# A change to a kernel

A Trainium2 kernel in raw Bass for eight cores. Each change is traced through the code before it is run; then its result is given, and at the end why.

## The inputs

From the reference program:

~~~python
D_MODEL = 1024
BATCH = 8
SEQ = 2048
DEPTH = 1
RET_HEADS = 4
RET_DK = 64
RET_DV = 128
RET_CHUNK = 128
RET_ROPE_BASE = 10000.0
SWA_HEADS = 8
SWA_KV_HEADS = 2
SWA_HEAD_DIM = 64
SWA_GROUP = SWA_HEADS // SWA_KV_HEADS
WINDOW = 128
SWA_BLOCK = WINDOW
NUM_BUCKETS = 32
MAX_DISTANCE = 128
RET_QK = RET_HEADS * RET_DK
RET_V = RET_HEADS * RET_DV
SWA_Q = SWA_HEADS * SWA_HEAD_DIM
SWA_KV = SWA_KV_HEADS * SWA_HEAD_DIM
D_MIX = RET_V + SWA_Q
SPLIT_SIZES = (RET_QK, RET_QK, RET_V, RET_V, SWA_Q, SWA_KV, SWA_KV, SWA_Q)
D_IN = sum(SPLIT_SIZES)
NORM_EPS = 1e-6
GN_EPS = 1e-5
NEG_INF = -1e30
def setup_inputs(seed: int = 0) -> dict:
    key = jax.random.key(seed)
    ks = jax.random.split(key, 9)
    f32 = jnp.float32
    x = jax.random.normal(ks[0], (BATCH, SEQ, D_MODEL), f32)
    norm_w = 1.0 + 0.02 * jax.random.normal(ks[1], (D_MODEL,), f32)
    w_in = jax.random.normal(ks[2], (D_MODEL, D_IN), f32) * D_MODEL ** -0.5
    ret_norm_w = 1.0 + 0.02 * jax.random.normal(ks[3], (RET_V,), f32)
    q_norm_w = 1.0 + 0.02 * jax.random.normal(ks[4], (SWA_HEAD_DIM,), f32)
    k_norm_w = 1.0 + 0.02 * jax.random.normal(ks[5], (SWA_HEAD_DIM,), f32)
    sinks = 0.5 * jax.random.normal(ks[6], (SWA_HEADS,), f32)
    rel_bias = 0.1 * jax.random.normal(ks[7], (NUM_BUCKETS, SWA_HEADS), f32)
    w_out = jax.random.normal(ks[8], (D_MIX, D_MODEL), f32) * D_MIX ** -0.5
    return {"x": x, "norm_w": norm_w, "w_in": w_in, "ret_norm_w": ret_norm_w,
            "q_norm_w": q_norm_w, "k_norm_w": k_norm_w, "sinks": sinks,
            "rel_bias": rel_bias, "w_out": w_out}
~~~

## The kernel

This version passes the check below. Parts that the changes do not touch are left out, as marked.

~~~python
import math
from contextlib import ExitStack
import numpy as np
import concourse.bass as bass
import concourse.mybir as mybir
from concourse.bass_utils import run_bass_kernel_spmd
F32 = mybir.dt.float32
BF16 = mybir.dt.bfloat16
AF = mybir.ActivationFunctionType
ALU = mybir.AluOpType
AX = mybir.AxisListType
D_MODEL = 1024
SEQ = 2048
NT = SEQ // 128
D_IN = 2816
# ... lines 16 to 18 left out
C_QK, C_V, C_RG, C_SQ, C_SKV, C_SG = 0, 512, 1024, 1536, 2048, 2304
LEAD = 4
NXS = 4
# ... lines 22 to 36 stand in the diff
    return sum(p[4] // 2 for p in PIECES[:n + 1])
def pieces_of(matrix, c0):
    return [n for n, p in enumerate(PIECES) if p[0] == matrix and p[1] == c0]
# ... lines 40 to 70 left out
def build_nc():
# ... lines 72 to 75 left out
    win_d = din("w_in", [D_MODEL, D_IN])
    wout_d = din("w_out", [D_MODEL, D_MODEL])
# ... lines 78 to 81 left out
    with ExitStack() as es:
        def sb(name, shape, dt=F32):
            return es.enter_context(nc.sbuf_tensor("s_" + name, list(shape), dt))
        def sem(name):
            return es.enter_context(nc.semaphore(name))
        def sems(text):
            return [sem(name) for name in text.split()]
        w_in_bf = sb("w_in_bf", [128, 8, D_IN], BF16)
        w_out_bf = sb("w_out_bf", [128, 8, D_MODEL], BF16)
        par = sb("par", [128, P_N])
# ... lines 92 to 100 left out
        EBc = sb("EBc", [128, 8, 128])
        EBp = sb("EBp", [128, 8, 128])
        st = [sb(f"st{i}", [128, D_MODEL]) for i in range(4)]
        xs = [sb(f"xs{i}", [128, D_MODEL]) for i in range(NXS)]
        xr = [sb(f"xr{i}", [128, D_MODEL]) for i in range(NXR)]
        rt = [sb(f"rt{i}", [128, 512]) for i in range(4)]
        ss = [sb(f"ss{i}", [128, 4]) for i in range(2)]
        xn = [sb(f"xn{i}", [128, D_MODEL], BF16) for i in range(2)]
# ... lines 109 to 133 left out
        bank = [es.enter_context(nc.psum_tensor(f"p_b{i}", [128, 512], F32)) for i in range(8)]
        def bank_bf(i):
            return bank[i][:, :].bitcast(BF16)
        Tst = par[:, P_RB:P_RB + 256].rearrange("p (a e) -> p a e", a=2)
        wslot = [st[0], st[1], st[2], st[3], xr[0], xr[1], xr[2], Pff, gates, ys]
# ... lines 139 to 152 stand in the diff
            return P_V[f] if f < LEAD else B_V
        def b_sq(f):
            return P_SQ[f] if f < LEAD else B_SQ
        def b_skv(f):
            return P_SKV[f] if f < LEAD else B_SKV
        dx = [sem(f"x_in{i}") for i in range(NXS)]
        dxr = [sem(f"x_again{i}") for i in range(NXR)]
        drt = [sem(f"rope_in{i}") for i in range(4)]
        dw = [sem(f"weights_in{i}") for i in range(10)]
        d_xT = [sem(f"xT_in{i}") for i in range(2)]
        d_qkT = [sem(f"qkT_in{i}") for i in range(2)]
        d_qnT = [sem(f"qnT_in{i}") for i in range(2)]
        d_mTr, d_mTs = sems("mT_ret mT_swa")
        d_par, d_ohb = sems("par_in ohb_in")
        d_out = [sem(f"out{i}") for i in range(2 * NXR)]
# ... lines 168 to 176 stand in the diff
            "dve_ag dve_y dve_den dve_rec dve_ms dve_ot dve_qkw dve_mt dve_kwq dve_EBc dve_EBp dve_cast")
        g_set, g_xn, g_qkr, g_p, g_mr, g_gs, g_cast = sems(
            "pool_set pool_xn pool_qkr pool_P pool_mr pool_gs pool_cast")
        def rot_view(table):
            return table.rearrange("p (h d) -> p h d", h=8).unsqueeze(2).to_broadcast([128, 8, 2, 32])
# ... lines 182 to 191 stand in the diff
            else:
                engine.wait_ge(d_qkT[t % 2], 16 * ((t - LEAD) // 2 + 1))
        def wait_qnT(engine, t):
            if t < LEAD:
                engine.wait_ge(a_qnT, t + 1)
            else:
                engine.wait_ge(d_qnT[t % 2], 16 * ((t - LEAD) // 2 + 1))
        def cast_operands(n, k):
            matrix, c0, cols, first, _ = PIECES[n]
            c = first + k
            out = (w_out_bf if matrix else w_in_bf)[:, c, c0:c0 + cols]
            scale = P_RW if matrix else P_NW
            return out, wslot[piece_slot(n)][:, k * cols:(k + 1) * cols], par[:, scale + c:scale + c + 1]
# ... lines 205 to 211 stand in the diff
                    last = max(n for n in range(len(PIECES)) if piece_slot(n) == 4 + t)
                    sp.wait_ge(v_cast, casts_done(last))
                    sp.wait_ge(g_cast, casts_done(last))
                else:
                    sp.wait_ge(d_out[2 * (t % NXR)], 16 * (t // NXR))
                    sp.wait_ge(d_out[2 * (t % NXR) + 1], 16 * (t // NXR))
                sp.dma_start(out=xr[t % NXR][:, :], in_=x_d[t * 128:(t + 1) * 128, :]).then_inc(dxr[t % NXR], 16)
            def load_rot(t):
# ... lines 220 to 241 stand in the diff
            def turn_qk(f):
                sp.wait_ge(g_qkr, 2 * f + 2)
                if f > LEAD:
                    sp.wait_ge(p_pr, f - LEAD)
                sp.dma_start_transpose(out=qkT[f % 5][:, :, :], in_=qkr[f % 5][:, :]).then_inc(d_qkT[f % 2], 16)
            def turn_qn(f):
                sp.wait_ge(v_qn, f + 1)
                sp.wait_ge(v_kn, 2 * f + 2)
                if f > LEAD + 1:
                    sp.wait_ge(p_s, n_scores(f - LEAD))
                sp.dma_start_transpose(out=qknT[f % 6][:, :, :], in_=qkn[f % 2][:, :]).then_inc(d_qnT[f % 2], 16)
            def turn_ret(t):
                sp.wait_ge(g_mr, t + 1)
                if t > 1:
                    sp.wait_ge(p_o, 2 * t - 2)
                sp.dma_start_transpose(out=mT[t % 2][:, 0:4, :], in_=mixed[:, 0:512]).then_inc(d_mTr, 16)
            def turn_swa(t):
                sp.wait_ge(v_ms, 2 * t + 2)
                if t > 1:
                    sp.wait_ge(p_o, 2 * t - 2)
                sp.dma_start_transpose(out=mT[t % 2][:, 4:8, :], in_=mixed[:, 512:1024]).then_inc(d_mTs, 16)
            load_x(0)
# ... lines 264 to 290 stand in the diff
                    turn_swa(t - 1)
                if t + 7 < NT:
                    load_x(t + 7)
                if t + 6 < NT:
                    load_rot(t + 6)
# ... lines 296 to 299 left out
                if f + 2 < NT:
                    turn_x(f + 2)
                if t > 0:
                    store(t - 1, 0)
# ... lines 304 to 309 stand in the diff
            store(NT - 1, 0)
            store(NT - 1, 1)
            for i in range(2 * NXR):
# ... lines 313 to 324 stand in the diff
            def project(t, out, c0, n, done):
                wait_xT(pe, t)
                for c in range(8):
                    if t == 0:
                        last = [m for m in pieces_of(0, c0) if PIECES[m][3] <= c][-1]
                        half = PIECES[last][4] // 2
                        k = c - PIECES[last][3]
                        if k < half:
                            pe.wait_ge(v_cast, casts_done(last) - half + k + 1)
                        if k >= half:
                            pe.wait_ge(g_cast, casts_done(last) - half + k - half + 1)
                    ins = pe.matmul(out[:, 0:n], xT[t % NXT][:, c, :], w_in_bf[:, c, c0:c0 + n],
# ... lines 337 to 396 stand in the diff
            def transpose_qn(f):
                pe.wait_ge(v_qn, f + 1)
                pe.wait_ge(v_kn, 2 * f + 2)
                for p in range(5):
                    ins = pe.transpose(T_QN[f][:, p * 128:(p + 1) * 128], qkn[f % 2][:, p * 128:(p + 1) * 128], ident[:, :])
                ins.then_inc(p_tqn, 1)
# ... lines 403 to 405 left out
                          qknT[t % 6][lo:lo + 64, 0:4, :].rearrange("p h i -> p (h i)"),
                          start=True, stop=True).then_inc(p_s, 1)
# ... lines 408 to 416 stand in the diff
                    pe.wait_ge(v_ot, 2 * t - 2)
                for g in range(2):
# ... lines 419 to 430 left out
                                    start=True, stop=True)
                ins.then_inc(p_ps, 1)
# ... lines 433 to 439 stand in the diff
                    ins = pe.matmul(B_KV[:, p * 256:(p + 1) * 256], qkr[t % 5][:, 256 + p * 128:256 + (p + 1) * 128],
                                    vb[t % 5][:, p * 256:(p + 1) * 256], start=True, stop=True)
# ... lines 442 to 455 left out
            def attend(t):
                pe.wait_ge(g_p, n_scores(t + 1))
                if t + 1 < NT:
# ... lines 459 to 465 stand in the diff
                    for hg in range(4):
                        ins = pe.matmul(out[:, hg, :], Pbf[2 * g][:, hg * 128:(hg + 1) * 128], vext[t % 6][:, g, :],
# ... lines 468 to 472 left out
            def out_proj(t, hf):
# ... lines 474 to 481 left out
                for c in range(8):
                    if t == 0:
                        last = [m for m in pieces_of(1, hf * 512) if PIECES[m][3] <= c][-1]
                        if c % 2 == 0:
                            pe.wait_ge(v_cast, casts_done(last))
                        if c % 2 == 1:
                            pe.wait_ge(g_cast, casts_done(last))
# ... lines 489 to 500 left out
                if i % 64 == 63:
                    ins.then_inc(p_e, 1)
# ... lines 503 to 535 stand in the diff
                ret_scores(t)
                if f < NT:
                    proj_sq(f)
# ... lines 539 to 541 left out
                if f < NT:
                    proj_skv(f)
# ... lines 544 to 548 left out
            out_proj(NT - 1, 0)
            out_proj(NT - 1, 1)
# ... lines 551 to 559 stand in the diff
                act.wait_ge(a_sum, t + 1)
                if t == 0:
                    act.wait_ge(v_set, 2)
                act.activation(ss[t % 2][:, 1:2], ss[t % 2][:, 0:1], AF.Ln, bias=eps6[:, 0:1],
# ... lines 564 to 569 stand in the diff
                act.activation(EBp[:, :, half * 64:(half + 1) * 64].rearrange("p h i -> p i h"),
                               B_E[half][:, :].rearrange("p (i h) -> p i h", h=8), AF.Exp,
                               bias=mtmp[:, 5:6], scale=1.0).then_inc(a_e, 1)
            def copy_v(f):
                act.wait_ge(p_v, f + 1)
                if f > LEAD:
                    act.wait_ge(p_pr, f - LEAD)
                act.activation(vb[f % 5][:, :], b_v(f)[:, :], AF.Copy).then_inc(a_vb, 1)
            def square_q(f):
                act.wait_ge(p_sq, f + 1)
                if f > 0:
                    act.wait_ge(v_redq, f)
                act.activation(sqj[:, 0:512], b_sq(f)[:, :], AF.Square).then_inc(a_sqq, 1)
            def square_k(f):
                act.wait_ge(p_skv, f + 1)
                if f > 0:
                    act.wait_ge(v_redk, f)
                act.activation(sqj[:, 512:640], b_skv(f)[:, 0:128], AF.Square).then_inc(a_sqk, 1)
            def copy_sv(f):
                if f == 0:
                    act.wait_ge(g_set, 8)
                if f > 5:
                    act.wait_ge(p_pv, 2 * (f - 4))
                act.activation(vext[f % 6][:, :, 0:64], b_skv(f)[:, 128:256].rearrange("p (g d) -> p g d", g=2),
                               AF.Copy).then_inc(a_vx, 1)
            def qk_norm(f):
                act.wait_ge(v_redq, f + 1)
                act.wait_ge(v_redk, f + 1)
                act.activation(ssq[f % 5][:, 10:20], ssq[f % 5][:, 0:10], AF.Ln, bias=eps6[:, 0:1],
                               scale=1.0 / 64).then_inc(a_lnq, 1)
                act.wait_ge(a_lnq, f + 1)
                if f > 4:
                    act.wait_ge(v_kn, 2 * f - 8)
                act.activation(ssq[f % 5][:, 20:30], ssq[f % 5][:, 10:20], AF.Exp, scale=-0.5).then_inc(a_rq, 1)
            def copy_qkT(f):
                act.wait_ge(p_tqk, f + 1)
                act.activation(qkT[f][:, :, :], T_QK[f][:, 0:512].rearrange("p (a t) -> p a t", a=4),
                               AF.Copy).then_inc(a_qkT, 1)
            def copy_qnT(f):
                act.wait_ge(p_tqn, f + 1)
                act.activation(qknT[f][:, :, :], T_QN[f][:, 0:640].rearrange("p (a t) -> p a t", a=5),
                               AF.Copy).then_inc(a_qnT, 1)
# ... lines 612 to 621 left out
            def exps(t, which):
                for g in range(2):
# ... lines 624 to 627 left out
                    act.activation(Pf[n % 2], (B_SP if which else B_SC)[g][:, :], AF.Exp, bias=mtmp[:, 6:7],
                                   scale=1.0).then_inc(a_p, 1)
            def gn_norm(t):
                act.wait_ge(v_ag, t + 1)
                b = bmv[t % 2]
                act.activation(b[:, 8:12], b[:, 0:8].rearrange("p (h s) -> p h s", s=2)[:, :, 1], AF.Ln,
                               bias=eps5[:, 0:1], scale=1.0).then_inc(a_lng, 1)
                act.wait_ge(a_lng, t + 1)
                if t > 1:
# ... lines 637 to 666 stand in the diff
                if f < NT:
# ... lines 668 to 673 stand in the diff
                    square_q(f)
                    square_k(f)
                    copy_sv(f)
                gn_norm(t)
                if f < NT:
                    qk_norm(f)
                gate_ret(t)
                gate_swa(t)
        def dve_program(dve):
            def cast(n):
                half = PIECES[n][4] // 2
                dve.wait_ge(dw[piece_slot(n)], 16 * slot_turn(n))
                for k in range(half):
                    out, landed, scale = cast_operands(n, k)
                    dve.tensor_scalar(out, landed, scale, None, ALU.mult, ALU.bypass).then_inc(v_cast, 1)
            def copy_xT(t):
                dve.wait_ge(p_x, t + 1)
                for hf in range(2):
                    dve.tensor_copy(xT[t][:, hf * 4:(hf + 1) * 4, :],
                                    T_X[t][:, hf * 512:(hf + 1) * 512].rearrange("p (c t) -> p c t", c=4)).then_inc(v_xT, 1)
            def rotate(f):
                dve.wait_ge(p_qk, f + 1)
                dve.wait_ge(drt[f % 4], 16 * (f // 4 + 1))
                if f > 0:
                    dve.wait_ge(g_qkr, 2 * f)
                dve.tensor_tensor(halves(t1), halves(b_qk(f)), rot_view(rt[f % 4][:, 0:256]), ALU.mult)
                dve.tensor_tensor(halves(t2), halves(b_qk(f)), rot_view(rt[f % 4][:, 256:512]), ALU.mult).then_inc(v_rot, 1)
            def sum_k(f):
                dve.wait_ge(a_sqk, f + 1)
                if f > 4:
                    dve.wait_ge(a_lnq, f - 4)
                dve.tensor_reduce(ssq[f % 5][:, 8:10], sqj[:, 512:640].rearrange("p (h d) -> p h d", h=2), AX.X,
                                  ALU.add).then_inc(v_redk, 1)
            def sum_q(f):
                dve.wait_ge(a_sqq, f + 1)
                if f > 4:
                    dve.wait_ge(a_lnq, f - 4)
                dve.tensor_reduce(ssq[f % 5][:, 0:8], sqj[:, 0:512].rearrange("p (h d) -> p h d", h=8), AX.X,
                                  ALU.add).then_inc(v_redq, 1)
            def scale_qk(f):
                dve.wait_ge(a_rq, f + 1)
                if 1 < f < LEAD + 2:
                    dve.wait_ge(p_tqn, f - 1)
                if f >= LEAD + 2:
                    wait_qnT(dve, f - 2)
                rrq = ssq[f % 5][:, 20:28].rearrange("p (g h) -> p h g", g=2).unsqueeze(3).to_broadcast([128, 4, 2, 64])
                dve.tensor_tensor(qkn[f % 2][:, 0:512].rearrange("p (h g d) -> p h g d", h=4, g=2),
                                  b_sq(f)[:, :].rearrange("p (g h d) -> p h g d", g=2, h=4), rrq, ALU.mult).then_inc(v_qn, 1)
                if f == 0:
                    dve.wait_ge(v_kwq, 2)
                for g in range(2):
                    dve.scalar_tensor_tensor(qkn[f % 2][:, 512 + g * 64:512 + (g + 1) * 64], b_skv(f)[:, g * 64:(g + 1) * 64],
                                             ssq[f % 5][:, 28 + g:29 + g], kwq_bc[:, g * 64:(g + 1) * 64],
                                             ALU.mult, ALU.mult).then_inc(v_kn, 1)
# ... lines 728 to 776 left out
            def denominators(t, g):
                dve.wait_ge(p_pv, 2 * t + g + 1)
                if t == 0:
                    dve.wait_ge(a_es, 1)
# ... lines 781 to 788 left out
            def mix_swa(t, g):
# ... lines 790 to 793 left out
                dve.tensor_tensor(mixed[:, 512 + g * 256:512 + (g + 1) * 256].rearrange("p (h d) -> p h d", h=4),
                                  out[:, :, 0:64], gs2[:, g * 256:(g + 1) * 256].rearrange("p (h d) -> p h d", h=4),
                                  ALU.mult).then_inc(v_ms, 1)
# ... lines 797 to 808 left out
            dve.tensor_tensor(res, rb, rb3[:, :], ALU.subtract).then_inc(v_rbm, 1)
# ... lines 810 to 812 left out
            dve.tensor_tensor(res, res, rbm[:, :], ALU.subtract).then_inc(v_rbm, 1)
# ... lines 814 to 817 left out
            dve.tensor_copy(ident[:, :], par[:, P_ID:P_ID + 128]).then_inc(v_ident, 1)
            qkw = t2[:, 0:64]
            dve.tensor_tensor(qkw, par[:, P_QW:P_QW + 64], par[:, P_KW:P_KW + 64], ALU.mult).then_inc(v_qkw, 1)
            dve.wait_ge(v_qkw, 1)
            dve.tensor_reduce(mtmp[:, 0:1], qkw, AX.X, ALU.max, apply_absolute_value=True).then_inc(v_mt, 1)
            dve.tensor_reduce(mtmp[:, 1:2], par[:, P_SK:P_SK + 8], AX.X, ALU.max).then_inc(v_mt, 1)
            dve.tensor_reduce(mtmp[:, 2:3], par[:, P_RB:P_RB + 256], AX.X, ALU.max).then_inc(v_mt, 1)
            for g in range(2):
                dve.tensor_scalar(kwq_bc[:, g * 64:(g + 1) * 64], qkw, 0.125, None, ALU.mult,
                                  ALU.bypass).then_inc(v_kwq, 1)
            dve.wait_ge(v_mt, 3)
            dve.tensor_scalar(mtmp[:, 5:6], mtmp[:, 2:3], -1.0, None, ALU.mult, ALU.bypass)
            dve.scalar_tensor_tensor(mtmp[:, 3:4], mtmp[:, 0:1], 8.0, mtmp[:, 2:3], ALU.mult, ALU.add).then_inc(v_mt, 1)
# ... lines 831 to 834 left out
            dve.tensor_tensor(mtmp[:, 6:7], mtmp[:, 2:3], mtmp[:, 4:5], ALU.subtract).then_inc(v_mt, 1)
            dve.wait_ge(v_mt, 6)
# ... lines 837 to 884 stand in the diff
                f = t + LEAD
                if f < NT:
                    rotate(f)
                if t == 0:
                    cast(sg[0])
# ... lines 890 to 897 stand in the diff
                if t + 1 < NT:
                    state_bf(t)
                if f < NT:
                    sum_q(f)
                    sum_k(f)
                normalize(t)
                if t > 0:
                    residual(t - 1, 0)
# ... lines 906 to 913 stand in the diff
                denominators(t, 1)
# ... lines 915 to 922 stand in the diff
            def cast(n):
                half = PIECES[n][4] // 2
                pool.wait_ge(dw[piece_slot(n)], 16 * slot_turn(n))
                for k in range(half, 2 * half):
                    out, landed, scale = cast_operands(n, k)
                    pool.tensor_scalar(out, landed, scale, 1.0, ALU.mult, ALU.mult).then_inc(g_cast, 1)
            def scale_x(t):
                pool.wait_ge(a_rs, t + 1)
                pool.tensor_scalar(xn[t % 2][:, :], xs[t % NXS][:, :], ss[t % 2][:, 2:3], 1.0, ALU.mult,
                                   ALU.mult).then_inc(g_xn, 1)
            def rotate(f):
                pool.wait_ge(v_rot, f + 1)
                if f > LEAD:
                    pool.wait_ge(p_kv, f - LEAD)
                a, b, o = halves(t1), halves(t2), halves(qkr[f % 5])
                pool.tensor_tensor(o[:, :, 0, :], a[:, :, 0, :], b[:, :, 1, :], ALU.subtract).then_inc(g_qkr, 1)
                pool.tensor_tensor(o[:, :, 1, :], a[:, :, 1, :], b[:, :, 0, :], ALU.add).then_inc(g_qkr, 1)
            def weigh_scores(t, which):
                EB = EBp if which else EBc
                if t == 0:
                    pool.wait_ge(v_ebc, 1)
                if t == 1 and which:
                    pool.wait_ge(v_ebp, 1)
                if t > 0:
                    pool.wait_ge(p_pv, 2 * t)
                for g in range(2):
                    n = n_scores(t) + 2 * which + g
                    pool.wait_ge(a_p, n + 1)
                    pool.tensor_tensor(Pbf[2 * g + which][:, :], Pf[n % 2],
                                       EB[:, g * 4:(g + 1) * 4, :].rearrange("p h i -> p (h i)"),
                                       ALU.mult).then_inc(g_p, 1)
            def mix_ret(t):
# ... lines 955 to 958 left out
                pool.tensor_tensor(mixed[:, 0:512], ybuf, gate_r, ALU.mult).then_inc(g_mr, 1)
            def gate_den(t, g):
# ... lines 961 to 964 left out
                pool.tensor_tensor(gs2[:, g * 256:(g + 1) * 256].rearrange("p (h d) -> p h d", h=4),
                                   gate_s[:, g * 256:(g + 1) * 256].rearrange("p (h d) -> p h d", h=4),
                                   den[t % 2][:, 8 + g * 4:8 + (g + 1) * 4].unsqueeze(2).to_broadcast([128, 4, 64]),
                                   ALU.mult).then_inc(g_gs, 1)
# ... lines 969 to 971 left out
                pool.memset(vext[i][:, :, :], 1.0).then_inc(g_set, 1)
# ... lines 973 to 1023 stand in the diff
            block.scalar(act_program)
# ... lines 1025 to 1029 left out
def kernel(x, norm_w, w_in, ret_norm_w, q_norm_w, k_norm_w, sinks, rel_bias, w_out):
# ... lines 1031 to 1036 left out
    par = np.concatenate([
        f(norm_w).reshape(8, 128).T, f(ret_norm_w).reshape(4, 128).T, np.ones((128, 4), np.float32),
        row(q_norm_w), row(k_norm_w), row(sinks), row(rel_bias), _CONSTS["ident"], _CONSTS["maskc"]], axis=1)
    shared = {
        "w_in": f(w_in), "w_out": f(w_out), "par": np.ascontiguousarray(par), "rope": _CONSTS["rope"],
# ... lines 1042 to 1047 left out
~~~

## The check

Each version is built for the chip and then run in the instruction-level simulator with its race detector on. The run must end, and the outputs must be finite and agree with the reference within bounds. A version can fail by a data race, a semaphore race, a deadlock, NaN or inf, wrong values, a read of memory that it has not written, or a refusal by the build. The simulator fills memory that was never written with NaN and refuses most reads of bytes that still belong to an earlier tile.

## Change 1, to the kernel above

~~~diff
--- before.py
+++ after.py
@@ -22,15 +22,15 @@
 NXR = 3
 NXT = 7
 P_NW, P_RW, P_QW, P_KW, P_SK, P_RB, P_ID, P_MC, P_N = 0, 8, 16, 80, 144, 152, 408, 536, 664
-W_FRONT = [(0, c0, 512, c, 2) for c0 in (C_QK, C_V, C_SQ) for c in (0, 2, 4, 6)]
-W_FRONT += [(0, C_SKV, 256, c, 4) for c in (0, 4)]
+W_FRONT = [(0, C_SQ, 512, c, 2) for c in (0, 2, 4, 6)] + [(0, C_SKV, 256, c, 4) for c in (0, 4)]
+W_FRONT += [(0, c0, 512, c, 2) for c0 in (C_QK, C_V) for c in (0, 2, 4, 6)]
 W_GATES = [(0, c0, 512, c, 2) for c0 in (C_RG, C_SG) for c in (0, 2, 4, 6)]
 W_OUT = [(1, c0, 512, c, 2) for c0 in (0, 512) for c in (0, 2, 4, 6)]
 PIECES = W_FRONT + W_GATES + W_OUT
 N_FRONT = len(W_FRONT)
-LATE_SLOTS = (0, 1, 2, 3, 5, 6)
+LATE_SLOTS = (4, 5, 6, 0, 1, 2, 3, 4, 5, 6, 0, 1, 2, 3, 0, 1)
 def piece_slot(n):
-    return n % 10 if n < N_FRONT else LATE_SLOTS[(n - N_FRONT) % 6]
+    return n % 10 if n < N_FRONT else LATE_SLOTS[n - N_FRONT]
 def slot_turn(n):
     return sum(piece_slot(m) == piece_slot(n) for m in range(n + 1))
 def casts_done(n):
@@ -139,14 +139,13 @@
         B_QK, B_V, B_SQ, B_SKV, B_RG, B_SG = bank[0], bank[1], bank[0], bank[1], bank[2], bank[3]
         B_SC, B_SP, B_PS = [bank[6], bank[4]], [bank[5], bank[7]], [bank[6], bank[4]]
         B_KV, B_PR, B_O, B_PV = bank[5], bank[4], [bank[7], bank[6]], [bank[5], bank[7]]
-        P_QK = [bank[0], bank[1], bank[2], bank[7]]
-        P_V = [bank[5], bank[6], bank[0], bank[1]]
-        P_SQ = [bank[2], bank[5], bank[6], bank[7]]
-        P_SKV = [bank[0], bank[1], bank[4], bank[3]]
+        P_SQ = [bank[0], bank[1], bank[2], bank[7]]
+        P_SKV = [bank[5], bank[6], bank[3], bank[4]]
+        P_QK, P_V = P_SKV, P_SQ
         B_E = [bank[5], bank[6]]
-        T_X = [bank_bf(i) for i in (3, 4, 3, 4, 0)]
-        T_QK = [bank_bf(i) for i in (3, 4, 3, 4)]
-        T_QN = [bank_bf(i) for i in (2, 5, 6, 7)]
+        T_X = [bank_bf(i) for i in (3, 4, 3, 4, 5, 7)]
+        T_QN = [bank_bf(i) for i in (0, 1, 2, 7)]
+        T_QK = [bank_bf(i) for i in (5, 6, 3, 4)]
         def b_qk(f):
             return P_QK[f] if f < LEAD else B_QK
         def b_v(f):
@@ -168,9 +167,9 @@
         (p_e, p_x, p_qk, p_v, p_sq, p_skv, p_tqk, p_rg, p_sg, p_tqn, p_s, p_ps, p_kv, p_pr, p_pv, p_o) = sems(
             "pe_bias pe_xT pe_qk pe_v pe_sq pe_skv pe_qkT pe_rg pe_sg pe_qnT pe_s pe_ps pe_kv pe_pr pe_pv pe_o")
         (a_sum, a_ln, a_rs, a_vb, a_sqq, a_sqk, a_vx, a_lnq, a_rq, a_qkT, a_gr, a_gs, a_qnT, a_p, a_lng, a_gn,
-         a_e, a_es) = sems(
+         a_e, a_es, a_xn) = sems(
             "act_sum act_ln act_rs act_vb act_sqq act_sqk act_vext act_lnq act_rq act_qkT act_gr act_gs act_qnT "
-            "act_P act_lng act_gn act_E act_esink")
+            "act_P act_lng act_gn act_E act_esink act_xn")
         (v_set, v_ident, v_oh, v_rb, v_rbm, v_xT, v_rot, v_redq, v_redk, v_qn, v_kn, v_sT, v_T, v_Tb, v_bn, v_ag, v_y, v_den,
          v_rec, v_ms, v_ot, v_qkw, v_mt, v_kwq, v_ebc, v_ebp, v_cast) = sems(
             "dve_set dve_ident dve_oh dve_rb dve_rbm dve_xT dve_rot dve_redq dve_redk dve_qn dve_kn dve_sT dve_T dve_Tb dve_bn "
@@ -182,10 +181,15 @@
         def halves(tile):
             return tile[:, :].rearrange("p (h f d) -> p h f d", h=8, f=2)
         def wait_xT(engine, t):
-            if t <= LEAD:
+            if t < LEAD + 2:
                 engine.wait_ge(v_xT, 2 * t + 2)
             else:
-                engine.wait_ge(d_xT[t % 2], 16 * ((t - LEAD - 1) // 2 + 1))
+                engine.wait_ge(d_xT[t % 2], 16 * ((t - LEAD - 2) // 2 + 1))
+        def wait_xn(engine, t):
+            if t < LEAD + 2:
+                engine.wait_ge(a_xn, t + 1)
+            else:
+                engine.wait_ge(g_xn, t - LEAD - 1)
         def wait_qkT(engine, t):
             if t < LEAD:
                 engine.wait_ge(a_qkT, t + 1)
@@ -205,7 +209,7 @@
         def sp_program(sp):
             def load_x(t):
                 if t >= NXS:
-                    sp.wait_ge(g_xn, t - NXS + 1)
+                    wait_xn(sp, t - NXS)
                 sp.dma_start(out=xs[t % NXS][:, :], in_=x_d[t * 128:(t + 1) * 128, :]).then_inc(dx[t % NXS], 16)
             def load_xr(t):
                 if t < NXR:
@@ -220,22 +224,24 @@
                 if t >= 4:
                     sp.wait_ge(v_rot, t - 3)
                 sp.dma_start(out=rt[t % 4][:, :], in_=rope_d[t * 128:(t + 1) * 128, :]).then_inc(drt[t % 4], 16)
+            def load_piece(n):
+                matrix, c0, cols, first, chunks = PIECES[n]
+                before = [m for m in range(n) if piece_slot(m) == piece_slot(n)]
+                if before:
+                    sp.wait_ge(v_cast, casts_done(before[-1]))
+                    sp.wait_ge(g_cast, casts_done(before[-1]))
+                src = (wout_d if matrix else win_d).rearrange("(c p) n -> p c n", p=128)
+                sp.dma_start(out=wslot[piece_slot(n)][:, :].rearrange("p (c n) -> p c n", c=chunks),
+                             in_=src[:, first:first + chunks, c0:c0 + cols]).then_inc(dw[piece_slot(n)], 16)
             def load_w(matrix, c0):
                 for n in pieces_of(matrix, c0):
-                    _, _, cols, first, chunks = PIECES[n]
-                    before = [m for m in range(n) if piece_slot(m) == piece_slot(n)]
-                    if before:
-                        sp.wait_ge(v_cast, casts_done(before[-1]))
-                        sp.wait_ge(g_cast, casts_done(before[-1]))
-                    src = (wout_d if matrix else win_d).rearrange("(c p) n -> p c n", p=128)
-                    sp.dma_start(out=wslot[piece_slot(n)][:, :].rearrange("p (c n) -> p c n", c=chunks),
-                                 in_=src[:, first:first + chunks, c0:c0 + cols]).then_inc(dw[piece_slot(n)], 16)
+                    load_piece(n)
             def store(t, hf):
                 sp.wait_ge(v_ot, 2 * t + hf + 1)
                 sp.dma_start(out=out_d[t * 128:(t + 1) * 128, hf * 512:(hf + 1) * 512],
                              in_=xr[t % NXR][:, hf * 512:(hf + 1) * 512]).then_inc(d_out[2 * (t % NXR) + hf], 16)
             def turn_x(t):
-                sp.wait_ge(g_xn, t + 1)
+                wait_xn(sp, t)
                 if t >= NXT:
                     sp.wait_ge(p_sg, t - NXT + 1)
                 sp.dma_start_transpose(out=xT[t % NXT][:, :, :], in_=xn[t % 2][:, :]).then_inc(d_xT[t % 2], 16)
@@ -264,27 +270,31 @@
             sp.dma_start(out=t1[0:96, 0:264], in_=ohb_d).then_inc(d_ohb, 16)
             sp.dma_start(out=par[:, :], in_=par_d).then_inc(d_par, 16)
             load_x(1)
+            sq, out1 = pieces_of(0, C_SQ), pieces_of(1, 512)
+            load_piece(sq[0])
+            load_piece(sq[1])
+            load_x(2)
+            load_piece(sq[2])
+            load_piece(sq[3])
+            load_x(3)
+            load_w(0, C_SKV)
+            load_rot(0)
+            load_rot(1)
             load_w(0, C_QK)
-            load_rot(0)
-            load_x(2)
-            load_rot(1)
-            load_x(3)
-            load_w(0, C_V)
             load_rot(2)
             load_rot(3)
-            load_w(0, C_SQ)
-            load_w(0, C_SKV)
+            load_w(0, C_V)
             load_x(4)
-            load_rot(4)
             load_w(0, C_RG)
             load_x(5)
             load_w(0, C_SG)
-            turn_x(LEAD + 1)
+            load_rot(4)
             load_x(6)
             load_w(1, 0)
             load_xr(0)
             load_rot(5)
-            load_w(1, 512)
+            load_piece(out1[0])
+            load_piece(out1[1])
             for t in range(NT):
                 f = t + LEAD
                 if t > 0:
@@ -304,6 +314,9 @@
                 turn_ret(t)
                 if f < NT:
                     turn_qn(f)
+                if t == 0:
+                    load_piece(out1[2])
+                    load_piece(out1[3])
                 if t > 0:
                     store(t - 1, 1)
             turn_swa(NT - 1)
@@ -313,12 +326,13 @@
                 sp.wait_ge(d_out[i], 16 * len(range(i // 2, NT, NXR)))
         def pe_program(pe):
             def transpose_x(t):
-                pe.wait_ge(g_xn, t + 1)
+                pe.wait_ge(a_xn, t + 1)
                 if t == 2 or t == 3:
                     pe.wait_ge(v_xT, 2 * (t - 1))
                 if t == LEAD:
-                    pe.wait_ge(v_kn, 2)
-                    pe.wait_ge(a_vx, 1)
+                    pe.wait_ge(a_qkT, 1)
+                if t == LEAD + 1:
+                    pe.wait_ge(a_vb, LEAD)
                 for c in range(8):
                     ins = pe.transpose(T_X[t][:, c * 128:(c + 1) * 128], xn[t % 2][:, c * 128:(c + 1) * 128], ident[:, :])
                 ins.then_inc(p_x, 1)
@@ -337,60 +351,47 @@
                                     start=c == 0, stop=c == 7)
                 ins.then_inc(done, 1)
             def proj_qk(f):
+                if f < LEAD:
+                    pe.wait_ge(v_kn, 2 * f + 2)
+                    pe.wait_ge(a_vx, f + 1)
+                if f == LEAD:
+                    pe.wait_ge(a_vb, 1)
                 if f > LEAD:
                     pe.wait_ge(v_qn, f)
                 project(f, b_qk(f), C_QK, 512, p_qk)
             def proj_v(f):
-                if f < 2:
-                    pe.wait_ge(a_e, 2)
-                if f == 2 or f == 3:
-                    pe.wait_ge(v_rot, f - 1)
+                if f < LEAD:
+                    pe.wait_ge(a_qnT, f + 1)
                 if f == LEAD:
-                    pe.wait_ge(v_kn, 4)
-                    pe.wait_ge(a_vx, 2)
+                    pe.wait_ge(a_vb, 2)
                 if f > LEAD:
                     pe.wait_ge(v_kn, 2 * f)
                     pe.wait_ge(a_vx, f)
                 project(f, b_v(f), C_V, 512, p_v)
             def proj_sq(f):
-                if f == 0:
-                    pe.wait_ge(v_rot, 3)
-                if f == 1 or f == 2:
-                    pe.wait_ge(a_vb, f)
-                if f == 3:
-                    pe.wait_ge(v_rot, 4)
                 if f >= LEAD:
                     pe.wait_ge(v_rot, f + 1)
                 project(f, b_sq(f), C_SQ, 512, p_sq)
             def proj_skv(f):
-                if f == 0 or f == 1:
-                    pe.wait_ge(a_vb, f + 3)
-                if f == 2:
-                    pe.wait_ge(a_qkT, 4)
-                if f == 3:
-                    pe.wait_ge(a_qkT, 3)
+                if f < 2:
+                    pe.wait_ge(a_e, 2)
                 if f >= LEAD:
                     pe.wait_ge(a_vb, f + 1)
                 project(f, b_skv(f), C_SKV, 256, p_skv)
             def proj_rg(t):
                 if t == 0:
-                    pe.wait_ge(a_qnT, 1)
+                    pe.wait_ge(a_vb, 3)
                 if t > 0:
                     pe.wait_ge(a_gr, t)
                 project(t, B_RG, C_RG, 512, p_rg)
             def proj_sg(t):
                 if t == 0:
-                    pe.wait_ge(v_kn, 2 * LEAD)
-                    pe.wait_ge(a_vx, LEAD)
+                    pe.wait_ge(a_qkT, 3)
                 if t > 0:
                     pe.wait_ge(a_gs, t)
                 project(t, B_SG, C_SG, 512, p_sg)
             def transpose_qk(f):
                 pe.wait_ge(g_qkr, 2 * f + 2)
-                if f == 0 or f == 1:
-                    pe.wait_ge(v_xT, 2 * (f + 3))
-                if f == 2 or f == 3:
-                    pe.wait_ge(a_qkT, f - 1)
                 for p in range(4):
                     ins = pe.transpose(T_QK[f][:, p * 128:(p + 1) * 128], qkr[f % 5][:, p * 128:(p + 1) * 128], ident[:, :])
                 ins.then_inc(p_tqk, 1)
@@ -408,9 +409,7 @@
             def scores_cur(t):
                 wait_qnT(pe, t)
                 if t == 0:
-                    pe.wait_ge(a_qnT, 3)
-                    pe.wait_ge(v_kn, 6)
-                    pe.wait_ge(a_vx, 3)
+                    pe.wait_ge(a_qkT, LEAD)
                 if t > 0:
                     pe.wait_ge(v_y, t)
                 if t > 1:
@@ -433,7 +432,7 @@
             def ret_state(t):
                 pe.wait_ge(a_vb, t + 1)
                 if t == 0:
-                    pe.wait_ge(a_qnT, 2)
+                    pe.wait_ge(v_xT, 2 * LEAD + 2)
                 if t > 0:
                     pe.wait_ge(a_p, n_scores(t) + 3)
                 for p in range(2):
@@ -459,7 +458,7 @@
                     pe.wait_ge(v_T, 2 * t + 2)
                 for g in range(2):
                     if g == 1 and t == 0:
-                        pe.wait_ge(a_qnT, LEAD)
+                        pe.wait_ge(v_xT, 2 * LEAD + 4)
                     if g == 1 and t > 0:
                         pe.wait_ge(v_ot, 2 * t - 1)
                     out = B_PV[g][:, 0:260].rearrange("p (h e) -> p h e", h=4)
@@ -503,33 +502,42 @@
             pe.wait_ge(v_ident, 1)
             transpose_x(0)
             transpose_x(1)
+            proj_sq(0)
+            proj_sq(1)
+            transpose_x(2)
+            proj_sq(2)
+            transpose_x(3)
+            proj_skv(0)
+            proj_skv(1)
+            proj_skv(2)
+            proj_sq(3)
+            proj_skv(3)
+            transpose_qn(0)
+            transpose_qn(1)
             proj_qk(0)
+            transpose_qn(2)
             proj_qk(1)
-            transpose_x(2)
+            transpose_qn(3)
             proj_qk(2)
-            transpose_x(3)
             proj_qk(3)
-            for f in range(LEAD):
-                proj_v(f)
-                transpose_qk(f)
-            for f in range(LEAD):
-                proj_sq(f)
-            for f in range(LEAD):
-                proj_skv(f)
-            transpose_qn(0)
+            transpose_qk(0)
+            transpose_qk(1)
+            proj_v(0)
+            transpose_qk(2)
+            proj_v(1)
+            transpose_qk(3)
+            proj_v(2)
+            proj_v(3)
             transpose_x(LEAD)
             for t in range(NT):
                 f = t + LEAD
                 if f < NT:
                     proj_qk(f)
-                if t == 0:
-                    transpose_qn(1)
-                    transpose_qn(2)
                 scores_cur(t)
                 if f < NT:
                     proj_v(f)
                 if t == 0:
-                    transpose_qn(3)
+                    transpose_x(LEAD + 1)
                 if t > 0:
                     scores_prev(t)
                 proj_rg(t)
@@ -551,9 +559,9 @@
         def act_program(act):
             def norm_stat(t):
                 act.wait_ge(dx[t % NXS], 16 * (t // NXS + 1))
-                if 1 < t < LEAD + 3:
+                if 1 < t < LEAD + 4:
                     act.wait_ge(p_x, t - 1)
-                if t >= LEAD + 3:
+                if t >= LEAD + 4:
                     wait_xT(act, t - 2)
                 act.activation(xn[t % 2][:, :], xs[t % NXS][:, :], AF.Square,
                                accum_out=ss[t % 2][:, 0:1]).then_inc(a_sum, 1)
@@ -564,6 +572,9 @@
                                scale=1.0 / D_MODEL).then_inc(a_ln, 1)
                 act.wait_ge(a_ln, t + 1)
                 act.activation(ss[t % 2][:, 2:3], ss[t % 2][:, 1:2], AF.Exp, scale=-0.5).then_inc(a_rs, 1)
+            def scale_x(t):
+                act.wait_ge(a_rs, t + 1)
+                act.activation(xn[t % 2][:, :], xs[t % NXS][:, :], AF.Copy, scale=ss[t % 2][:, 2:3]).then_inc(a_xn, 1)
             def bias_exp(half):
                 act.wait_ge(p_e, half + 1)
                 act.wait_ge(v_mt, 7)
@@ -637,30 +648,46 @@
                     act.wait_ge(v_y, t - 1)
                 act.activation(b[:, 12:16], b[:, 8:12], AF.Exp, scale=-0.5).then_inc(a_gn, 1)
             norm_stat(0)
+            scale_x(0)
             norm_stat(1)
+            scale_x(1)
             act.wait_ge(v_mt, 7)
             act.activation(esink[:, :], par[:, P_SK:P_SK + 8], AF.Exp, bias=mtmp[:, 4:5], scale=1.0).then_inc(a_es, 1)
             bias_exp(0)
             bias_exp(1)
             norm_stat(2)
+            scale_x(2)
+            square_q(0)
             norm_stat(3)
-            for f in range(LEAD):
-                copy_v(f)
-                copy_qkT(f)
-            for f in range(LEAD):
-                square_q(f)
-            norm_stat(4)
+            scale_x(3)
+            square_q(1)
+            square_q(2)
             square_k(0)
             copy_sv(0)
-            for f in range(LEAD):
-                qk_norm(f)
-                if f + 1 < LEAD:
-                    square_k(f + 1)
-                    copy_sv(f + 1)
-                if f > 0:
-                    copy_qnT(f - 1)
-            norm_stat(5)
-            copy_qnT(3)
+            square_k(1)
+            copy_sv(1)
+            qk_norm(0)
+            square_k(2)
+            copy_sv(2)
+            qk_norm(1)
+            square_q(3)
+            square_k(3)
+            copy_sv(3)
+            qk_norm(2)
+            copy_qnT(0)
+            qk_norm(3)
+            for f in range(1, LEAD):
+                copy_qnT(f)
+            copy_qkT(0)
+            copy_qkT(1)
+            copy_v(0)
+            copy_qkT(2)
+            copy_v(1)
+            norm_stat(4)
+            scale_x(4)
+            copy_qkT(3)
+            copy_v(2)
+            copy_v(3)
             for t in range(NT):
                 f = t + LEAD
                 exps(t, 0)
@@ -668,6 +695,9 @@
                     copy_v(f)
                 if t > 0:
                     exps(t, 1)
+                if t == 0:
+                    norm_stat(LEAD + 1)
+                    scale_x(LEAD + 1)
                 if f + 2 < NT:
                     norm_stat(f + 2)
                 if f < NT:
@@ -837,48 +867,49 @@
             dve.tensor_scalar(mtmp[:, 4:5], mtmp[:, 4:5], -1.0, None, ALU.mult, ALU.bypass).then_inc(v_mt, 1)
             qk, v_, sq, skv = pieces_of(0, C_QK), pieces_of(0, C_V), pieces_of(0, C_SQ), pieces_of(0, C_SKV)
             rg, sg = pieces_of(0, C_RG), pieces_of(0, C_SG)
+            out0, out1 = pieces_of(1, 0), pieces_of(1, 512)
             copy_xT(0)
+            cast(sq[0])
+            copy_xT(1)
+            cast(sq[1])
+            dve.wait_ge(a_e, 2)
+            dve.tensor_tensor(EBc[:, :, :], EBp[:, :, :],
+                              par[:, P_MC:P_MC + 128].unsqueeze(1).to_broadcast([128, 8, 128]), ALU.mult).then_inc(v_ebc, 1)
+            cast(sq[2])
+            dve.wait_ge(v_ebc, 1)
+            dve.tensor_tensor(EBp[:, :, :], EBp[:, :, :], EBc[:, :, :], ALU.subtract).then_inc(v_ebp, 1)
+            cast(sq[3])
+            copy_xT(2)
+            sum_q(0)
+            cast(skv[0])
+            sum_q(1)
+            cast(skv[1])
+            copy_xT(3)
+            sum_q(2)
+            sum_k(0)
+            scale_qk(0)
+            sum_k(1)
             cast(qk[0])
-            copy_xT(1)
+            scale_qk(1)
+            sum_k(2)
+            sum_q(3)
             cast(qk[1])
+            scale_qk(2)
+            sum_k(3)
             cast(qk[2])
+            scale_qk(3)
             cast(qk[3])
             rotate(0)
             rotate(1)
-            copy_xT(2)
             cast(v_[0])
+            rotate(2)
             cast(v_[1])
-            copy_xT(3)
-            rotate(2)
+            rotate(3)
             cast(v_[2])
             cast(v_[3])
-            rotate(3)
-            cast(sq[0])
-            dve.wait_ge(a_e, 2)
-            dve.tensor_tensor(EBc[:, :, :], EBp[:, :, :],
-                              par[:, P_MC:P_MC + 128].unsqueeze(1).to_broadcast([128, 8, 128]), ALU.mult).then_inc(v_ebc, 1)
-            cast(sq[1])
-            dve.wait_ge(v_ebc, 1)
-            dve.tensor_tensor(EBp[:, :, :], EBp[:, :, :], EBc[:, :, :], ALU.subtract).then_inc(v_ebp, 1)
-            cast(sq[2])
-            cast(sq[3])
-            cast(skv[0])
-            sum_q(0)
-            cast(skv[1])
-            sum_q(1)
-            sum_q(2)
-            sum_q(3)
-            sum_k(0)
-            scale_qk(0)
-            sum_k(1)
-            scale_qk(1)
+            cast(rg[0])
             copy_xT(LEAD)
-            cast(rg[0])
-            sum_k(2)
-            scale_qk(2)
             cast(rg[1])
-            sum_k(3)
-            scale_qk(3)
             cast(rg[2])
             cast(rg[3])
             for t in range(NT):
@@ -890,8 +921,12 @@
                     cast(sg[1])
                 mask_ret(t)
                 if t == 0:
+                    copy_xT(LEAD + 1)
                     cast(sg[2])
                     cast(sg[3])
+                if t == 1:
+                    for n in out1:
+                        cast(n)
                 if t + 1 < NT:
                     update_state(t)
                 stats(t)
@@ -906,8 +941,8 @@
                 if f < NT:
                     scale_qk(f)
                 if t == 0:
-                    for n in pieces_of(1, 0):
-                        cast(n)
+                    cast(out0[0])
+                    cast(out0[1])
                 if t > 0:
                     residual(t - 1, 1)
                 denominators(t, 0)
@@ -915,8 +950,8 @@
                 mix_swa(t, 0)
                 mix_swa(t, 1)
                 if t == 0:
-                    for n in pieces_of(1, 512):
-                        cast(n)
+                    cast(out0[2])
+                    cast(out0[3])
             residual(NT - 1, 0)
             residual(NT - 1, 1)
         def pool_program(pool):
@@ -973,51 +1008,41 @@
             pool.wait_ge(d_par, 16)
             qk, v_, sq, skv = pieces_of(0, C_QK), pieces_of(0, C_V), pieces_of(0, C_SQ), pieces_of(0, C_SKV)
             rg, sg = pieces_of(0, C_RG), pieces_of(0, C_SG)
-            scale_x(0)
-            cast(qk[0])
-            scale_x(1)
-            cast(qk[1])
-            cast(qk[2])
-            cast(qk[3])
+            for n in sq + skv + qk:
+                cast(n)
             rotate(0)
+            cast(v_[0])
             rotate(1)
-            scale_x(2)
-            cast(v_[0])
-            scale_x(3)
             cast(v_[1])
+            rotate(2)
             cast(v_[2])
-            rotate(2)
+            rotate(3)
             cast(v_[3])
-            rotate(3)
-            for n in sq + skv:
-                cast(n)
-            scale_x(4)
             for n in rg:
                 cast(n)
-            scale_x(5)
             for t in range(NT):
                 f = t + LEAD
-                if t == 0:
-                    for n in sg[0:2]:
+                weigh_scores(t, 0)
+                if t == 0:
+                    cast(sg[0])
+                    cast(sg[1])
+                if f < NT:
+                    rotate(f)
+                if t == 0:
+                    cast(sg[2])
+                    cast(sg[3])
+                if t > 0:
+                    weigh_scores(t, 1)
+                if t == 1:
+                    for n in pieces_of(1, 512):
                         cast(n)
-                weigh_scores(t, 0)
-                if f < NT:
-                    rotate(f)
-                if t == 0:
-                    for n in sg[2:4]:
-                        cast(n)
-                if t > 0:
-                    weigh_scores(t, 1)
                 if f + 2 < NT:
                     scale_x(f + 2)
-                if t == 0:
-                    for n in pieces_of(1, 0):
-                        cast(n)
                 mix_ret(t)
                 gate_den(t, 0)
                 gate_den(t, 1)
                 if t == 0:
-                    for n in pieces_of(1, 512):
+                    for n in pieces_of(1, 0):
                         cast(n)
         with nc.Block() as block:
             block.tensor(pe_program)
~~~

### Trace

1. The diff in order.
- PIECES puts SQ and SKV first. LATE_SLOTS becomes a 16-entry list and includes slot 4.
- PSUM maps P_SQ, P_SKV, P_QK, P_V, T_X (six entries), T_QN and T_QK change.
- Semaphore `a_xn` is new. `wait_xT` and the new `wait_xn` switch at LEAD + 2 = 6.
- SP: `load_x` and `turn_x` use `wait_xn`, `load_piece` is split out, the load order changes, and the last two `out1` pieces load inside t=0.
- PE: bank waits and the prologue order change; `transpose_x(5)` replaces a DMA turn.
- ACT: new `scale_x` for tiles 0 to 5; prologue reordered.
- DVE: prologue reordered, `copy_xT(5)` added, `out0` cast in t=0 and `out1` in t=1.
- Pool: loses `scale_x(0..5)`; casts reordered.

2. Piece numbers: SQ 0-3, SKV 4-5, QK 6-9, V 10-13, RG 14-17, SG 18-21, out0 22-25, out1 26-29. Late slots: RG 4,5,6,0; SG 1,2,3,4; out0 5,6,0,1; out1 2,3,0,1. The list has 16 entries for 16 late pieces, and each piece has 1024 columns. `casts_done(n)` needs casts in piece order on both engines. DVE: sq, skv, qk, v, rg, sg0-1, sg2-3, out0[0-1], out0[2-3], then out1 at t=1. Pool: sq+skv+qk, v, rg, sg, out0 at the end of t=0, out1 at t=1. Both match.

3. Can a slot be overwritten early? `load_piece` waits both cast counts of `before[-1]`: RG3 (17, slot 0) waits piece 10, SG3 (21, slot 4) waits 14, out1[2] (28) waits 24. `load_xr(0)` takes the largest piece in slot 4, now 21; xr1 takes 22 and xr2 takes 23. Pff, gates and ys hold QK pieces 7, 8, 9. Their first other use follows `scores_cur(0)` or later work, and PE had by then waited for every QK cast in `proj_qk(0)`. Covered.

4. PE banks, prologue.
- x0 to bank 3, x1 to 4; sq0 to 0, sq1 to 1; x2 to 3 after v_xT 2; sq2 to 2; x3 to 4 after v_xT 4.
- skv0 and skv1 to 5 and 6, after `a_e` 2, the reader of B_E.
- skv2 to 3: no explicit bank wait, but `project` runs `wait_xT(pe, 2)`, v_xT ≥ 6, which is the copy out of bank 3. sq3 to the unused bank 7. skv3 to 4 after v_xT ≥ 8.
- `transpose_qn(f)` to 0,1,2,7 waits v_qn ≥ f+1; `scale_qk` follows a_rq, hence v_redq and a_sqq, so ACT's square read has also ended.
- `proj_qk(f)` to 5,6,3,4 waits v_kn 2f+2 and a_vx f+1, both SKV readers. `transpose_qk(f)` into the same bank waits g_qkr 2f+2, which follows v_rot.
- `proj_v(f)` to 0,1,2,7 waits a_qnT f+1. `transpose_x(4)` to 5 waits a_qkT 1.

5. PE banks at t=0.
- `proj_qk(4)` in bank 0 waits a_vb 1; `proj_v(4)` in bank 1 waits a_vb 2.
- `scores_cur(0)` in 6 and 4 waits a_qkT 4, covering T_QK[1] and T_QK[3].
- `transpose_x(5)` in 7 waits a_vb 4. RG in 2 waits a_vb 3; SG in 3 waits a_qkT 3.
- `ret_state(0)` in 5 waits v_xT 10, the copy of x4. PV g=1 in 7 waits v_xT 12, the copy of x5.
- SKV 4 in 1 waits a_vb 5; SQ 4 in 0 waits v_rot 5.
In the new layout every reused bank listed above has a wait for its earlier readers.

6. Could ACT and DVE read one bank at once? `copy_sv(1)` precedes `qk_norm(0)`, `copy_sv(2)` precedes `qk_norm(1)`, and `copy_sv(3)` precedes `qk_norm(2)` on ACT, so `scale_qk(f)`, which waits a_rq f+1, follows the copies of its SKV bank. No collision is seen.

7. ACT against DVE, suspected deadlock. `square_q(1)` needs v_redq 1; DVE's `sum_q(0)` needs a_sqq 1, which ACT issues before `norm_stat(3)`. `copy_xT(2)` needs PE past `proj_sq(1)`, whose last cast sq[3] stands before it on DVE. `sum_k(0)` needs SKV casts, both earlier. `scale_qk(0)` needs `qk_norm(0)`, behind `square_k(1)`, which needs v_redk 1: issued earlier. `sum_q(3)` needs `square_q(3)`, after `qk_norm(1)`, needing `sum_q(2)` and `sum_k(1)`: both earlier. `scale_qk(2)` needs `qk_norm(2)`, after `square_k(3)` with v_redk 3: `sum_k(2)` is earlier. `scale_qk(3)` needs `sum_k(3)` and p_tqn 2; `transpose_qn(1)` precedes `proj_qk(0)`, so the missing qk[3] cast does not block it. This part advances.

8. V casts: DVE `rotate(2)` needs g_qkr 4 from Pool's `rotate(1)`, then `rotate(3)` needs 6; Pool interleaves V casts with its rotations in the same order. `transpose_qk(2)` stands behind `proj_v(0)` on PE, and ACT likewise has `copy_v(0)` before `copy_qkT(2)`. `scale_x(4)` needs p_x 3 and a loaded x4. No cycle.

9. SP around t=0. out0[3] waits the casts of sg0, `load_xr(0)` those of sg3. Those need `copy_xT(5)`, which needs x5, loaded before SG. Pool's sg2-3 stand behind `rotate(4)`, and rope 4 is issued before the stall. x6 is issued too, so `norm_stat(6)` and Pool's `scale_x(6)` proceed. Later SP waits for out0 on Pool at the end of t=0; the tiles SP then still owes (among them x6 turned, qk4 turned, qn4 turned and the first half of mT[0]) are first read after t=0. out1 is cast at t=1 by DVE after `mask_ret(1)`, which rests on `scores_prev(1)` and `ret_scores(1)`, and by Pool after `weigh_scores(1, 1)`, which rests on `scores_prev(1)`. `out_proj(0, ...)` is called on lines left out, but the printed PE lines put those two scores first.

10. `xn` and `ss` reuse. `norm_stat(t)` for 2..7 waits p_x t-1; for t=7 that is 6, satisfied by `transpose_x(5)`. For t=8 it waits `wait_xT(act, 6)`: d_xT[0] ≥ 16, and `turn_x(6)` is the first increment. t=7 uses d_xT[1] ≥ 16; t=15 uses 16*(9//2+1) = 80, the fifth odd turn. `wait_xn(6)` is g_xn 1, Pool's first scale. xT[5] exists since NXT is 7; `turn_x(7)` into xT[0] waits p_sg 1. `load_x(4)` waits a_xn 1, after both ACT reads of xs[0]. a_xn is incremented by ACT alone.

11. Is the new ACTIVATE legal? `AF.Copy, scale=ss[t % 2][:, 2:3]`, fp32 [128,1], SBUF in, bf16 SBUF out. The Trainium skill's "ScalarE: Activation LUTs" states that scale may be a [128,1] per-partition pointer operand applied before the function. `act.wait_ge(a_rs, t + 1)` orders the scalar write, and through a_ln and a_sum the junk Square write into the same `xn`. The builder's own rule for Copy is not printed.

12. Weighing. No unordered access, circular wait or unwritten read was found. The riskiest new access is `transpose_x(5)` into bank 7 between `copy_v(3)` and PV; `pe.wait_ge(a_vb, LEAD)` and `pe.wait_ge(v_xT, 2 * LEAD + 4)` close it. Remaining doubt lies in omitted waits such as those of `ret_scores` and `out_proj`. The forecast is that the version passes.

Verdict before the run: it passes the check (chance of passing: 86 in 100).

### Result

The version passed the check. It also gave the right result on a Trainium2 chip.

## Why change 1 passed

A near version deadlocked:

~~~text
DeadlockException: Deadlock detected!
simulate(): machine quiescent with 5 timeline(s) still parked — deadlock:
  Core 0: DVE waits for PE, PE waits for DVE.
  Core 0: DVE is stuck at I-3228 (EventSemaphore, just before kernel.py:745): pe_qnT (Sem146) is 1 and must be >= 2. PE I-337 (Matmult, kernel.py:402) would add 1, but comes 10 instructions after I-327, where PE is stuck; 2 more instructions would add to it.
  Core 0: PE is stuck at I-327 (EventSemaphore, just before kernel.py:350): dve_cast (Sem198) is 11 and must be >= 12. DVE I-3233 (TensorScalarPtr, kernel.py:713) would add 1, but comes 5 instructions after I-3228, where DVE is stuck; 20 more instructions would add to it.
[cut]
~~~

From that version to this one:

~~~diff
--- before.py
+++ after.py
@@ -513,7 +513,12 @@
             proj_sq(3)
             proj_skv(3)
-            for f in range(LEAD):
-                transpose_qn(f)
-                proj_qk(f)
+            transpose_qn(0)
+            transpose_qn(1)
+            proj_qk(0)
+            transpose_qn(2)
+            proj_qk(1)
+            transpose_qn(3)
+            proj_qk(2)
+            proj_qk(3)
             transpose_qk(0)
             transpose_qk(1)
~~~

The near version broke in the PE order between `transpose_qn` and `proj_qk(0)`. DVE casts `qk[3]` only after `scale_qk(3)`, whose line `dve.wait_ge(p_tqn, f - 1)` asks for `pe_qnT` 2. `proj_qk(0)` is the projection that waits for the QK casts: SQ and SKV give 4 + 4 DVE casts, so `qk[0]` to `qk[3]` end at `dve_cast` 9, 10, 11 and 12.

In the near version `transpose_qn(f)` and `proj_qk(f)` alternate. PE therefore enters `proj_qk(0)` with `pe_qnT` at 1 and stops at `dve_cast` 11, needing 12. DVE has cast `qk[2]` and is stuck at `pe_qnT` 1, needing 2, just ahead of the twelfth cast. The message prints exactly that pair.

The line that keeps this version right is `transpose_qn(1)` placed before `proj_qk(0)`. It brings `pe_qnT` to 2, DVE passes, and `qk[3]` is cast. `transpose_qn(1)` itself needs only `scale_qk(1)`, which DVE issues ahead of the wait. The rule comes from the code: each engine's program stops at its first unmet wait. The message confirms the cycle.

The trace in hindsight. The forecast was right. Step 7 decided it: it found that `scale_qk(3)` needs `p_tqn` 2 and that `transpose_qn(1)` precedes `proj_qk(0)`, the very order the near version lacked. Step 12 nevertheless ranked `transpose_x(5)` as the riskiest place.

Step 4 is false in "both SKV readers": three functions read that bank (four instructions, as `scale_qk` reads it once per `g`), since `square_k` reads it too. Its read is ordered through `a_sqk`, `v_redk` and `a_rq` before `v_kn`, so the conclusion stands.

Step 7 is loose in giving the `sq[3]` cast to `proj_sq(1)`: `project` waits for casts only under `if t == 0`, so the wait is in `proj_sq(0)`, which stands earlier on PE. Step 8 is not exact in "in the same order": Pool casts `v_[0]` before its `rotate(1)`, while DVE casts it after its own. Neither slip makes a cycle: `cast(sq[3])` precedes `copy_xT(2)` on DVE, and the V casts wait only for their loads, which wait for the SQ casts, and both engines make those before `rotate(0)`.

Step 9's list of tiles that SP "then still owes" is not shown by the printed lines alone: the waits for `out0` in `load_piece(out1[2])` and `load_piece(out1[3])` come after `turn_x(6)` and `turn_qn(4)`, and the earlier one, in `load_xr(1)` (piece 22, step 3), is called on a left-out line. Step 9 and the doubt in step 12 also rested on left-out lines of `out_proj` and `ret_scores`; the pass settles that they do not deadlock or race in the simulator. The result also settles step 11's doubt: the builder accepts `AF.Copy` with a [128,1] scale, and the chip run was right.

To carry over. When a prologue is reordered so that one engine interleaves weight casts with work that waits on PE, find the PE program's first wait on the last cast. Then check that every PE increment DVE needs before that cast is issued ahead of that wait.
